# A change to a kernel

A Trainium2 kernel in raw Bass. Each change is traced through the code before it is run; then its result is given, and at the end why.

## The inputs

From the reference program:

~~~python
D_MODEL = 2048
BATCH = 1
SEQ = 256
DEPTH = 1
N_MIXERS = 3
EPS = 1e-6
PLE_DIM = 256
D_FF = -(-8 * D_MODEL // (3 * 256)) * 256
SB_HEAD_DIM = 128
SB_HEADS = D_MODEL // SB_HEAD_DIM
Q_BLOCK = 128
S5_GROUP = 16
S5_GROUPS = D_MODEL // S5_GROUP
S5_STATE = 64
S5_CHUNK = 128
ML_HEADS = 8
ML_QK_DIM = D_MODEL // ML_HEADS // 2
ML_V_DIM = D_MODEL // ML_HEADS
ML_NQK = ML_HEADS * ML_QK_DIM
ML_IN = 2 * ML_NQK + 2 * D_MODEL + 2 * ML_HEADS
ML_CHUNK = 128
N_SB = (DEPTH + 2) // N_MIXERS
N_S5 = (DEPTH + 1) // N_MIXERS
N_ML = DEPTH // N_MIXERS
kernel_name = "hybrid_sb_s5_mlstm_trunk"
_drawn_inputs = setup_inputs
def setup_inputs(seed: int = 0) -> dict:
    key = jax.random.key(seed)
    ks = iter(jax.random.split(key, 40))
    def nrm(shape, scale):
        return jax.random.normal(next(ks), shape, jnp.float32) * scale
    D = D_MODEL
    G, P, GS = S5_GROUPS, S5_STATE, S5_GROUP
    n_idx = jnp.arange(P, dtype=jnp.float32)
    f_bias = jnp.linspace(3.0, 6.0, ML_HEADS, dtype=jnp.float32)
    return {
        "x": nrm((BATCH, SEQ, D), 1.0),
        "p": nrm((DEPTH, BATCH, SEQ, PLE_DIM), 1.0),
        "norm_mix": 1.0 + nrm((DEPTH, D), 0.02),
        "norm_ffn": 1.0 + nrm((DEPTH, D), 0.02),
        "sb_w_in": nrm((N_SB, D, 3 * D), D ** -0.5),
        "sb_q_gain": 1.0 + nrm((N_SB, SB_HEAD_DIM), 0.02),
        "sb_k_gain": 1.0 + nrm((N_SB, SB_HEAD_DIM), 0.02),
        "sb_w_out": nrm((N_SB, D, D), D ** -0.5),
        "s5_w_in": nrm((N_S5, D, D), D ** -0.5),
        "s5_lam_re": -0.5 * jnp.exp(nrm((N_S5, G, P), 0.05)),
        "s5_lam_im": math.pi * n_idx + nrm((N_S5, G, P), 0.05),
        "s5_log_dt": jax.random.uniform(next(ks), (N_S5, G), jnp.float32, math.log(1e-3), math.log(1e-1)),
        "s5_b_re": nrm((N_S5, G, P, GS), (2 * GS) ** -0.5),
        "s5_b_im": nrm((N_S5, G, P, GS), (2 * GS) ** -0.5),
        "s5_c_re": nrm((N_S5, G, GS, P), (2 * P) ** -0.5),
        "s5_c_im": nrm((N_S5, G, GS, P), (2 * P) ** -0.5),
        "s5_d": nrm((N_S5, G, GS), 1.0),
        "s5_w_glu": nrm((N_S5, D, D), D ** -0.5),
        "s5_w_out": nrm((N_S5, D, D), D ** -0.5),
        "ml_w_in": nrm((N_ML, D, ML_IN), D ** -0.5),
        "ml_gate_bias": jnp.concatenate([jnp.zeros((ML_HEADS,), jnp.float32), f_bias])[None, :] + nrm((N_ML, 2 * ML_HEADS), 0.1),
        "ml_head_gain": 1.0 + nrm((N_ML, ML_HEADS, ML_V_DIM), 0.02),
        "ml_w_out": nrm((N_ML, D, D), D ** -0.5),
        "ffn_w_gate": nrm((DEPTH, D, D_FF), D ** -0.5),
        "ffn_w_up": nrm((DEPTH, D, D_FF), D ** -0.5),
        "ffn_w_down": nrm((DEPTH, D_FF, D), D_FF ** -0.5),
        "ple_norm": 1.0 + nrm((DEPTH, D), 0.02),
        "ple_w_gate": nrm((DEPTH, D, D), D ** -0.5),
        "ple_w_proj": nrm((DEPTH, PLE_DIM, D), PLE_DIM ** -0.5),
    }
def setup_inputs(seed=0):
    import zlib
    import numpy as np
    out = dict(_drawn_inputs(seed))
    spreads = {}
    factors = {'norm_mix': 4.145, 'norm_ffn': 4.869, 'sb_q_gain': 8.0, 'sb_k_gain': 8.0, 'ple_norm': 8.0}
    for name, (base, spread) in spreads.items():
        noise = np.random.default_rng([zlib.crc32(name.encode()), seed]).standard_normal(out[name].shape)
        drawn = base * np.exp(spread * noise) if base else spread * noise
        out[name] = __import__('jax').numpy.asarray(drawn.astype(out[name].dtype))
    for name, factor in factors.items():
        out[name] = (out[name] * factor).astype(out[name].dtype)
    return out
~~~

## The kernel

This version passes the check below. Parts that the changes do not touch are left out, as marked.

~~~python
import itertools
from contextlib import ExitStack
import numpy as np
import concourse.bass as bass
from concourse import mybir
F32 = mybir.dt.float32
F32R = mybir.dt.float32r
ACT = mybir.ActivationFunctionType
ALU = mybir.AluOpType
AX_X = mybir.AxisListType.X
P = 128
NT = 512
WARM = 5, 1, 4, 2
SPLIT = 3
SQUARES = {2: (0,), 3: (1,), 4: (2,), 5: (3,), 6: (4, 5), 7: (6, 7)}
RING = 4
EPS = 1e-6
ROW = 512
MASKED = -1e30
def trunk(nc, x_in, p_in, g_mix, g_ffn, w_in, g_q, g_k, w_o, w_gate, w_up, w_down, g_ple, w_pg, w_pp, out):
    _, SEQ, D = x_in.shape
    TB = SEQ // P
    KD = D // P
    FF = w_gate.shape[1]
    KF = FF // P
    KP = w_pp.shape[0] // P
    HD = g_q.shape[1]
    HEADS = D // HD
    HG = NT // HD
    GROUPS = HEADS // HG
    XN = D // NT
    FN = FF // NT
    CB = NT // P
    assert TB == 2 and HD == P and D % NT == 0 and FF % NT == 0 and KP == 2 and KD == 16 and HG == 4
    D_UNITS = [[2 * i, 2 * i + 1] for i in range(KD // 2)]
    F_UNITS = [[2 * i, 2 * i + 1] for i in range(KF // 2)]
    G_UNITS = D_UNITS
    DU, FU, EU = len(D_UNITS), len(F_UNITS), len(G_UNITS) + 1
    AU = 3 * DU
    CU = 2 * DU
    B_HEAD = [(t, D_UNITS[u]) for t in range(2) for u in range(6)] + [(t, D_UNITS[u]) for t in range(2) for u in (6, 7)]
    BH = len(B_HEAD)
    B_END = [B_HEAD.index((t, D_UNITS[7])) for t in range(2)]
    assert all(n % RING == 0 for n in (AU, CU, XN * FU, XN * EU, BH, DU))
    A0 = 0
    B0 = A0 + GROUPS * AU
    B2 = B0 + BH
    C0 = B2 + (XN - 2) * DU
    D0 = C0 + FN * CU
    E0 = D0 + XN * FU
    TA, TBO = 0, 3 * GROUPS
    TC = TBO + XN
    TD = TC + 2 * FN
    TE = TD + XN
    A_P0, A_P1 = 0, 0
    B_P0, B_P1 = 2 * GROUPS, GROUPS
    C_P0, C_P1 = B_P0 + 2, B_P1 + 2
    D_P0 = C_P0 + FN
    E_P0, E_P1 = D_P0 + XN, C_P1 + FN
    X_ROUNDS = KD // 2 + 1
    B_LEFT = [(0, B_P0 + 1), (1, B_P1 + 1), (0, B_P0 + 2), (1, B_P1 + 2)]
    SETS0 = X_ROUNDS + 2 * GROUPS
    SETS0_T0, SETS0_T1 = (X_ROUNDS + 1) // 2 + 2 * GROUPS, X_ROUNDS // 2
    C_SET, E_SET = 0, 1
    LAST = XN - 1
    F_TURN, H_TURN, P_TURN = 0, LAST, LAST + FN
    A_EVERY, B_EVERY = 3, 2
    R_AT, W_AT = 3, 6
    Q_TURN, Q_UNITS, Q_HI, Q_LO = 13, 6, 20, 21
    Q = 32
    QN = P // Q
    QUADRANTS = list(itertools.product(range(QN), range(QN)))
    TURN_AT, TURN_UNITS = 2, 5
    TURN_HI, TURN_LO = TURN_AT + TURN_UNITS + 1, TURN_AT + TURN_UNITS + 2
    B_ADD, B_TURN, B_UNITS, B_HI, B_LO = (0, 5, 11), (1, 7, 13), 4, (5, 11, 17), (6, 12, 18)
    with ExitStack() as ctx:
        def sb(name, shape, dt=F32, where=ctx):
            return where.enter_context(nc.sbuf_tensor(name, shape, dt, align_bytes=32))
        def row(name, shape, dt=F32, where=ctx):
            return where.enter_context(nc.sbuf_tensor(name, shape, dt, align_bytes=ROW))
        def sem(name):
            return ctx.enter_context(nc.semaphore(name))
        x = row("x", [P, TB, D])
        xT = [row("xT_hi", [P, KD, SEQ], F32R), row("xT_lo", [P, KD, SEQ], F32R)]
        pT = [row("pT_hi", [P, KP, SEQ], F32R), row("pT_lo", [P, KP, SEQ], F32R)]
        raw = row("raw", [P, RING, 2, NT])
        w_parts = [row("w_hi", [P, RING, 2, NT], F32R), row("w_lo", [P, RING, 2, NT], F32R)]
        stage = row("stage", [P, TB, NT])
        ident = row("ident", [P, P])
        junk = sb("junk", [P, NT])
        gains = sb("gains", [P, 3 * KD + 2])
        MIX, FFN, PLE, QG, KG = 0, KD, 2 * KD, 3 * KD, 3 * KD + 1
        x_ssq = sb("x_ssq", [P, XN, TB])
        pair_sum = sb("pair_sum", [P, 2, TB])
        mean_sq = sb("mean_sq", [P, TB])
        newton = sb("newton", [P, TB * HG])
        rstd = sb("rstd", [P, TB])
        rstd2 = sb("rstd2", [P, TB])
        head_ssq = sb("head_ssq", [P, TB * HG])
# ... lines 100 to 103 left out
            def at(name, shape, dt=F32):
                return sb(name, shape, dt, attention)
            def at_row(name, shape, dt=F32):
                return row(name, shape, dt, attention)
# ... lines 108 to 128 left out
        acc = [[ctx.enter_context(nc.psum_tensor(f"acc{i}{tb}", [P, NT], F32)) for tb in range(TB)] for i in range(2)]
        Z = ctx.enter_context(nc.psum_tensor("Z", [P, NT], F32))
        R = ctx.enter_context(nc.psum_tensor("R", [P, NT], F32))
        T = [ctx.enter_context(nc.psum_tensor(f"T{i}", [P, 2, SEQ], F32)) for i in range(2)]
        O = T[1]
        landed = [sem(f"landed{s}") for s in range(RING)]
        hi_ready = sem("hi_ready")
        lo_ready = sem("lo_ready")
        unit_used = sem("unit_used")
# ... lines 138 to 143 left out
        half_done = sem("half_done")
        acc_free = [[sem(f"acc_free{i}{tb}") for tb in range(TB)] for i in range(2)]
# ... lines 146 to 157 left out
        q_side_ready = sem("q_side_ready")
        q_hi_ready = sem("q_hi_ready")
        qT_ready = sem("qT_ready")
        side_ready = sem("side_ready")
        side_hi_ready = sem("side_hi_ready")
        side_lo_ready = sem("side_lo_ready")
        x_ssq_ready = sem("x_ssq_ready")
        rstd_ready = sem("rstd_ready")
        pool_step = sem("pool_step")
        squares_ready = sem("squares_ready")
        head_ssq_ready = sem("head_ssq_ready")
        head_ms_ready = sem("head_ms_ready")
        head_r_ready = sem("head_r_ready")
        z_ready = sem("z_ready")
        z_masked = sem("z_masked")
        act_step = sem("act_step")
        softplus_ready = sem("softplus_ready")
        z_free = sem("z_free")
        log_1m_ready = sem("log_1m_ready")
        neg_hi_ready = sem("neg_hi_ready")
        neg_lo_ready = sem("neg_lo_ready")
        rest_ready = sem("rest_ready")
        exponent_ready = sem("exponent_ready")
        weight_ready = sem("weight_ready")
        weight_hi_ready = sem("weight_hi_ready")
        weight_lo_ready = sem("weight_lo_ready")
        v_hi_ready = sem("v_hi_ready")
        o_ready = sem("o_ready")
        oT_hi_ready = sem("oT_hi_ready")
        oT_ready = sem("oT_ready")
        x_stored = sem("x_stored")
        sig_ready = sem("sig_ready")
        x_final = sem("x_final")
        out_done = sem("out_done")
        def left(eng, pair, tiles):
            for tb in range(TB):
                eng.wait_ge(acc_free[pair][tb], tiles)
        def rounds_of_set(k):
            return SETS0_T0 + k + 1, SETS0_T1 + k + 1
        def slot(u):
            return u % RING
        block = ctx.enter_context(nc.Block())
        @block.sync
        def _(sp):
            def load(U, u, blocks, columns):
                n = len(blocks)
                if not isinstance(U, int) or U >= RING:
                    sp.wait_ge(lo_ready, U - RING + 1)
                src = columns[blocks[0] * P:(blocks[0] + n) * P, :].rearrange("(k p) n -> p k n", p=P)
                sp.dma_start(raw[:, slot(u), 0:n, :], src).then_inc(landed[slot(u)], 16)
            def group(g, skip=0):
                for part in range(skip, 3):
                    columns = w_in[:, part * D:(part + 1) * D][:, bass.ts(g, NT)]
                    for u in range(DU):
                        load(A0 + g * AU + part * DU + u, part * DU + u, D_UNITS[u], columns)
            def load_x(r):
                columns = slice(2 * r * P, (2 * r + 2) * P)
                sp.dma_start(x[:, :, columns], x_in[0, :, columns].rearrange("(t p) n -> p t n", p=P)).then_inc(x_loaded[r], 16)
            def load_half(u, i, signal):
                block = D_UNITS[u][i]
                sp.dma_start(raw[:, slot(u), i, :], w_in[block * P:(block + 1) * P, 0:NT]).then_inc(signal, 16)
            def load_x_tile(t):
                for tb in range(TB):
                    sp.dma_start(x[:, tb, bass.ts(t, NT)], x_in[0, tb * P:(tb + 1) * P, bass.ts(t, NT)]).then_inc(x_loaded[2 * t + tb], 16)
            load_x(0)
            for u in range(DU):
                if u < SPLIT:
# ... lines 225 to 235 left out
                sp.dma_start(gain_rows[i * KD:(i + 1) * KD, :],
                             g[0, :].rearrange("(c p) -> c p", p=P)).then_inc(gains_loaded, 16)
            for i, g in enumerate((g_q, g_k)):
                sp.dma_start(gain_rows[2 * KD + i:2 * KD + i + 1, :], g).then_inc(gains_loaded, 16)
            sp.dma_start(p_sb[:, :, :], p_in[0, 0].rearrange("(t p) n -> p t n", p=P)).then_inc(p_loaded, 16)
            group(0, skip=1)
            with nc.Fori(1, GROUPS, engines=[mybir.EngineType.SP], hint_back_edge=True) as g:
                group(g)
            for u, (t, blocks) in enumerate(B_HEAD):
                load(B0 + u, u, blocks, w_o[:, t * NT:(t + 1) * NT])
            with nc.Fori(0, XN - 2, engines=[mybir.EngineType.SP], hint_back_edge=True) as n:
                for u in range(DU):
                    load(B2 + n * DU + u, u, D_UNITS[u], w_o[:, 2 * NT:][:, bass.ts(n, NT)])
            with nc.Fori(0, FN, engines=[mybir.EngineType.SP], hint_back_edge=True) as j:
                for part, w in enumerate((w_gate, w_up)):
                    for u in range(DU):
                        load(C0 + j * CU + part * DU + u, u, D_UNITS[u], w[:, bass.ts(j, NT)])
            for n in range(XN):
                for u in range(FU):
                    load(D0 + n * FU + u, n * FU + u, F_UNITS[u], w_down[:, bass.ts(n, NT)])
            def load_gate(n):
                for u, blocks in enumerate(G_UNITS):
                    load(E0 + n * EU + u, n * EU + u, blocks, w_pg[:, bass.ts(n, NT)])
                load(E0 + n * EU + EU - 1, n * EU + EU - 1, list(range(KP)), w_pp[:, bass.ts(n, NT)])
            def store_out(n):
                for tb in range(TB):
                    sp.wait_ge(x_final, n * TB + tb + 1)
                    sp.dma_start(out[0, tb * P:(tb + 1) * P, :][:, bass.ts(n, NT)],
                                 x[:, tb, bass.ts(n, NT)]).then_inc(out_done, 16)
            load_gate(0)
            for n in range(1, XN):
                load_gate(n)
                store_out(n - 1)
            store_out(XN - 1)
            sp.wait_ge(out_done, 16 * XN * TB)
        @block.gpsimd
        def _(pool):
            HALF_MS = TB * HG
            pool.memset(ident[:, :], 0.0).then_inc(zeroed, 1)
            pool.wait_ge(zeroed, 1)
            pool.affine_select(out=ident[:, :], in_=ident[:, :], compare_op=ALU.not_equal, fill=1.0,
                               base=0, pattern=[[-1, P]], channel_multiplier=1).then_inc(consts_ready, 1)
            pool.memset(masks[:, 0:2, :], 1.0).then_inc(zeroed, 1)
            pool.memset(unseen[:, :, :], 0.0).then_inc(zeroed, 1)
            pool.memset(minus_half[:, :], -0.5).then_inc(zeroed, 1)
            pool.wait_ge(zeroed, 4)
            pool.affine_select(out=masks[:, 0, :], in_=masks[:, 0, :], compare_op=ALU.is_gt, fill=0.0,
                               base=0, pattern=[[-1, P]], channel_multiplier=1).then_inc(consts_ready, 1)
            pool.affine_select(out=unseen[:, :, :], in_=unseen[:, :, :], compare_op=ALU.is_gt, fill=MASKED,
                               base=0, pattern=[[0, 2], [1, P]], channel_multiplier=-1).then_inc(consts_ready, 1)
            def inverse_root(r, ms, n, step, scale=1.0, last=None):
                t = newton[:, 0:n]
                pool.wait_ge(pool_step, step)
                pool.tensor_tensor(r, ms, minus_half[:, 0:n], ALU.pow).then_inc(pool_step, 1)
                pool.wait_ge(pool_step, step + 1)
                pool.tensor_tensor(t, r, r, ALU.mult).then_inc(pool_step, 1)
                pool.wait_ge(pool_step, step + 2)
                pool.tensor_tensor(t, t, ms, ALU.mult).then_inc(pool_step, 1)
                pool.wait_ge(pool_step, step + 3)
                pool.tensor_scalar(t, t, -0.5 * scale, 1.5 * scale, ALU.mult, ALU.add).then_inc(pool_step, 1)
                pool.wait_ge(pool_step, step + 4)
                pool.tensor_tensor(r, r, t, ALU.mult).then_inc(pool_step if last is None else last, 1)
            NORM_STEPS = 8
            HEAD_STEPS = 5
            def norm(which, step):
                pool.wait_ge(x_ssq_ready, XN * TB * (which + 1))
                pool.tensor_tensor(pair_sum[:, :, :], x_ssq[:, 0:2, :], x_ssq[:, 2:4, :], ALU.add).then_inc(pool_step, 1)
                pool.wait_ge(pool_step, step + 1)
                pool.tensor_tensor(mean_sq[:, :], pair_sum[:, 0, :], pair_sum[:, 1, :], ALU.add).then_inc(pool_step, 1)
                pool.wait_ge(pool_step, step + 2)
                pool.tensor_scalar(mean_sq[:, :], mean_sq[:, :], 1.0 / D, EPS, ALU.mult, ALU.add).then_inc(pool_step, 1)
                inverse_root(rstd[:, :], mean_sq[:, :], TB, step + 3)
                pool.wait_ge(pool_step, step + 8)
                pool.tensor_tensor(rstd2[:, :], rstd[:, :], rstd[:, :], ALU.mult).then_inc(rstd_ready, 1)
            def head_norm(n, scale, step, pair_before, tiles_before):
                pool.wait_ge(head_ms_ready, TB * (n + 1))
                pool.tensor_scalar(head_ms[:, :], head_ms[:, :], EPS, 1.0, ALU.add, ALU.mult).then_inc(pool_step, 1)
                left(pool, pair_before, tiles_before)
                inverse_root(head_r[:, :], head_ms[:, :], HALF_MS, step + 1, scale, head_r_ready)
            def store_x(t, pair, tiles):
                left(pool, pair, tiles)
                pool.tensor_copy(x[:, :, bass.ts(t, NT)], stage[:, :, :]).then_inc(x_stored, 1)
            norm(0, 0)
            def head_norms(g):
                head_norm(2 * g, HD ** -0.5, NORM_STEPS + 2 * g * HEAD_STEPS, 1, A_P1 + g)
                head_norm(2 * g + 1, 1.0, NORM_STEPS + (2 * g + 1) * HEAD_STEPS, 0, A_P0 + 2 * g + 1)
            for g in range(GROUPS):
                head_norms(g)
            heads_end = NORM_STEPS + 2 * GROUPS * HEAD_STEPS
            for t in range(XN):
                store_x(t, *B_LEFT[t])
            norm(1, heads_end)
            for t in range(0, XN):
                store_x(t, 0, D_P0 + t + 1)
            norm(2, heads_end + NORM_STEPS)
        @block.scalar
        def _(act):
# ... lines 333 to 335 left out
            def hi(U, u, n):
                act.wait_ge(landed[slot(u)], 16 * (U // RING + 1) if isinstance(U, int) else U * (16 // RING) + 16 - slot(u) * (16 // RING))
                if not isinstance(U, int) or U >= RING:
                    act.wait_ge(unit_used, U - RING + 1)
                act.activation(w_parts[0][:, slot(u), 0:n, :], raw[:, slot(u), 0:n, :], ACT.Copy).then_inc(hi_ready, 1)
            def turn_x(r):
                act.wait_ge(T_ready, r + 1)
                for k in range(2):
                    c = 2 * r + k
                    last = act.activation(xT[0][:, c, :], T[r % 2][:, k, :], ACT.Copy, scale=gains[:, MIX + c:MIX + c + 1])
                last.then_inc(turned_hi, 1)
            def square_input(i):
                t, tb = i // 2, i % 2
                for half in range(2):
                    act.wait_ge(x_loaded[2 * t + half], 16)
                act.wait_ge(x_ssq_ready, i)
                act.activation(junk[:, :], x[:, tb, t * NT:(t + 1) * NT], ACT.Square,
                               accum_out=x_ssq[:, t, tb:tb + 1]).then_inc(x_ssq_ready, 1)
            def first_units(u):
                if u == 0:
                    act.wait_ge(block_turned, 1)
                    act.activation(xT[0][:, 0, :], T[0][:, 0, :], ACT.Copy, scale=gains[:, MIX:MIX + 1]).then_inc(block_hi_ready, 1)
                else:
                    turn_x(u)
                act.wait_ge(half_landed[u], 16)
                act.activation(w_parts[0][:, slot(u), 0, :], raw[:, slot(u), 0, :], ACT.Copy).then_inc(half_hi_ready, 1)
                if u == 0:
                    act.wait_ge(T_ready, 1)
                    act.activation(xT[0][:, 1, :], R[:, 0:SEQ], ACT.Copy, scale=gains[:, MIX + 1:MIX + 2]).then_inc(turned_hi, 1)
                act.wait_ge(landed[slot(u)], 16)
                act.activation(w_parts[0][:, slot(u), 1, :], raw[:, slot(u), 1, :], ACT.Copy).then_inc(hi_ready, 1)
            def turn_tile(t, gain, k):
                for b in range(2):
                    act.wait_ge(T_ready, SETS0 + 2 * k + b + 1)
                    for i in range(2):
                        c = t * CB + 2 * b + i
                        last = act.activation(xT[0][:, bass.ds(c, 1), :].rearrange("p a s -> p (a s)"), T[b][:, i, :], ACT.Copy,
                                              scale=gains[:, bass.ds(gain + c, 1)])
                    last.then_inc(turned_hi, 1)
            def side_hi(k, t, gain):
                act.wait_ge(side_ready, k + 1)
                for i in range(CB):
                    c = t * CB + i
                    last = act.activation(xT[0][:, bass.ds(c, 1), :].rearrange("p a s -> p (a s)"), side[:, i, :], ACT.Copy,
                                          scale=gains[:, bass.ds(gain + c, 1)])
                last.then_inc(side_hi_ready, 1)
            def square_tile(t, pair, tiles, done):
                left(act, pair, tiles)
                for tb in range(TB):
                    act.wait_ge(x_ssq_ready, done * TB + tb)
                    act.activation(junk[:, :], stage[:, tb, :], ACT.Square,
                                   accum_out=x_ssq[:, bass.ds(t, 1), tb:tb + 1].rearrange("p a b -> p (a b)")).then_inc(x_ssq_ready, 1)
            def square_heads(U, tile, n, pair):
                act.wait_ge(head_ssq_ready, n)
                act.wait_ge(half_done, tile + 1)
                act.activation(squares[:, 0, :], acc[pair][0][:, :], ACT.Square)
                act.wait_ge(unit_used, U + 1)
                act.activation(squares[:, 1, :], acc[pair][1][:, :], ACT.Square).then_inc(squares_ready, 1)
            def turn_heads(to, gain, r, pair_of_heads):
                act.wait_ge(T_ready, X_ROUNDS + r + 1)
                act.activation(to[0][:, 2 * pair_of_heads:2 * pair_of_heads + 2, :], T[0][:, :, :], ACT.Copy,
                               scale=gains[:, gain:gain + 1]).then_inc(turned_hi, 1)
            def keep_v(g, U):
                for tb in range(TB):
                    if tb == 0:
                        act.wait_ge(half_done, 3 * g + 3)
                    else:
                        act.wait_ge(unit_used, U + 1)
                    act.activation(v[0][:, tb, :], acc[0][tb][:, :], ACT.Copy, scale=rstd[:, tb:tb + 1]).then_inc(v_hi_ready, 1)
            def softplus_of(h):
                act.wait_ge(z_masked, h + 1)
                act.wait_ge(z_free, h)
                act.activation(softplus[:, :], Z[:, 0:3 * P], ACT.Abs).then_inc(act_step, 1)
                act.wait_ge(act_step, 2 * h + 1)
                act.activation(softplus[:, :], softplus[:, :], ACT.Exp, scale=-1.0).then_inc(act_step, 1)
                act.wait_ge(act_step, 2 * h + 2)
                act.activation(softplus[:, :], softplus[:, :], ACT.Ln, bias=1.0).then_inc(softplus_ready, 1)
            def weights_of(h, i):
                act.wait_ge(exponent_ready, h + 1)
                act.activation(weight[i][:, :], weight[i][:, :], ACT.Exp).then_inc(weight_ready, 1)
                act.wait_ge(weight_ready, h + 1)
                act.activation(weight_parts[i % 2][0][:, :], weight[i][:, :], ACT.Copy).then_inc(weight_hi_ready, 1)
            def keep_o(h):
                act.wait_ge(o_ready, h + 1)
                act.activation(oT[0][:, bass.ds(h, 1), :].rearrange("p a s -> p (a s)"), O[:, 0, :], ACT.Copy).then_inc(oT_hi_ready, 1)
            def attend(u, g, every):
                for h in range(HG):
                    if u == every * h + W_AT + 3:
                        keep_o(g * HG + h)
                    if u == every * h + R_AT + 4:
                        weights_of(g * HG + h, h)
                    if u == every * h + 3:
                        softplus_of(g * HG + h)
            def group(g, first=False):
                U0 = A0 + g * AU
                for u in range(AU):
# ... lines 432 to 442 left out
                    if first and u == DU:
                        act.wait_ge(T_ready, X_ROUNDS)
                        act.activation(pT[0][:, :, :], T[0][:, :, :], ACT.Copy).then_inc(turned_hi, 1)
                    if first and u == DU + 5:
                        act.wait_ge(gains_ready, 2)
# ... lines 448 to 476 left out
            def hidden_hi(j):
                act.wait_ge(side_ready, H_TURN + j + 1)
                act.activation(hT[0][:, bass.ds(j * CB, CB), :], side[:, :, :], ACT.Copy).then_inc(side_hi_ready, 1)
            def gate_up(j, first=False):
                U0 = C0 + j * CU
                for u in range(CU):
# ... lines 483 to 492 left out
                    if u == DU + 2:
# ... lines 494 to 499 left out
                        for tb in range(TB):
                            if tb == 0:
                                act.wait_ge(half_done, TC + 2 * j + 1)
                            else:
                                act.wait_ge(unit_used, U0 + DU)
# ... lines 505 to 509 left out
            def down(n, first=False):
                for u in range(FU):
                    hi(D0 + n * FU + u, n * FU + u, 2)
                    if u == 3 and not first:
                        square_tile(n - 1, 0, D_P0 + n, 2 * XN + n - 1)
                    if u == TURN_HI:
                        if first:
                            hidden_hi(FN - 1)
                        else:
                            side_hi(P_TURN + n - 1, n - 1, PLE)
# ... lines 520 to 534 left out
            def embed(n, first=False):
                U0 = E0 + n * EU
                for u in range(EU):
                    hi(U0 + u, n * EU + u, 2)
                    if first and u == 3:
                        square_tile(XN - 1, 0, E_P0, 3 * XN - 1)
                    if first and u == 5:
                        turn_tile(XN - 1, PLE, E_SET)
                    if not first and u == 1:
                        gate_out(n - 1, U0 - 2)
# ... lines 545 to 549 left out
        def _(dve):
            def lo(U, u, n):
                dve.wait_ge(hi_ready, U + 1)
                dve.tensor_tensor(w_parts[1][:, slot(u), 0:n, :], raw[:, slot(u), 0:n, :],
                                  w_parts[0][:, slot(u), 0:n, :].bitcast(F32), ALU.subtract).then_inc(lo_ready, 1)
            def turn_block(c, gain, b, k):
                return dve.scalar_tensor_tensor(
                    out=xT[1][:, bass.ds(c, 1), :].rearrange("p a s -> p (a s)"), in0=T[b][:, k, :],
                    scalar=gains[:, bass.ds(gain + c, 1)],
                    in1=xT[0][:, bass.ds(c, 1), :].rearrange("p a s -> p (a s)").bitcast(F32),
                    op0=ALU.mult, op1=ALU.subtract)
            def turn_tile(t, gain, k):
                for b in range(2):
                    dve.wait_ge(turned_hi, SETS0 + 2 * k + b + 1)
                    turn_block(t * CB + 2 * b, gain, b, 0)
                    turn_block(t * CB + 2 * b + 1, gain, b, 1).then_inc(T_free[b], 1)
            def half_lo(u, i):
                return dve.tensor_tensor(w_parts[1][:, slot(u), i, :], raw[:, slot(u), i, :],
                                         w_parts[0][:, slot(u), i, :].bitcast(F32), ALU.subtract)
# ... lines 569 to 595 left out
            def norm_heads(n, pair, rounds, q_turned):
                dve.wait_ge(head_r_ready, n + 1)
                dve.wait_ge(T_ready, X_ROUNDS + rounds)
                dve.wait_ge(q_side_ready, q_turned)
                for tb in range(TB):
                    root = head_r[:, tb * HG:(tb + 1) * HG].unsqueeze(2).broadcast_to([P, HG, HD])
                    dve.scalar_tensor_tensor(out=normed[:, tb, :].rearrange("p (h d) -> p h d", d=HD),
                                             in0=acc[pair][tb][:, :].rearrange("p (h d) -> p h d", d=HD),
                                             scalar=rstd[:, tb:tb + 1], in1=root,
                                             op0=ALU.mult, op1=ALU.mult).then_inc(acc_free[pair][tb], 1)
            def turn_q(g, i):
                if i == 0:
                    left(dve, 0, A_P0 + 2 * g + 1)
                    dve.wait_ge(qT_ready, g)
                for a, b in QUADRANTS[i * QN * QN // Q_UNITS:(i + 1) * QN * QN // Q_UNITS]:
                    last = dve.transpose(
                        q_side[b * Q:(b + 1) * Q, :, :].rearrange("p h (t s) -> p t h s", t=TB)[:, :, :, a * Q:(a + 1) * Q],
                        normed[a * Q:(a + 1) * Q, :, :].rearrange("p t (h d) -> p t h d", d=HD)[:, :, :, b * Q:(b + 1) * Q])
                if i == Q_UNITS - 1:
                    last.then_inc(q_side_ready, 1)
            def turn_heads(to, gain, r, pair_of_heads):
                part = slice(2 * pair_of_heads, 2 * pair_of_heads + 2)
                dve.wait_ge(turned_hi, X_ROUNDS + r + 1)
                dve.scalar_tensor_tensor(out=to[1][:, part, :], in0=T[0][:, :, :], scalar=gains[:, gain:gain + 1],
                                         in1=to[0][:, part, :].bitcast(F32), op0=ALU.mult,
                                         op1=ALU.subtract).then_inc(T_free[0], 1)
            def keep_v(g):
                for tb in range(TB):
                    dve.wait_ge(v_hi_ready, TB * g + tb + 1)
                    dve.scalar_tensor_tensor(out=v[1][:, tb, :], in0=acc[0][tb][:, :], scalar=rstd[:, tb:tb + 1],
                                             in1=v[0][:, tb, :].bitcast(F32), op0=ALU.mult,
                                             op1=ALU.subtract).then_inc(acc_free[0][tb], 1)
            def mask_scores(u, g, every):
                for i in range(HG):
                    if u == every * i + 3:
                        h = g * HG + i
                        own = Z[:, 0:3 * P].rearrange("p (b q) -> p b q", q=P)[:, 0:3:2, :]
                        dve.wait_ge(z_ready, h + 1)
                        dve.tensor_tensor(own, own, unseen[:, :, :], ALU.add).then_inc(z_masked, 1)
            def log_terms(h, i):
                neg = neg_parts[i % 2]
                dve.wait_ge(softplus_ready, h + 1)
                dve.wait_ge(neg_lo_ready, h)
                dve.scalar_tensor_tensor(out=neg_log_1m[:, :], in0=Z[:, 0:3 * P], scalar=0.0, in1=softplus[:, :],
                                         op0=ALU.max, op1=ALU.add).then_inc(log_1m_ready, 1)
                dve.scalar_tensor_tensor(out=weight[i][:, :], in0=Z[:, 0:3 * P], scalar=0.0, in1=softplus[:, :],
                                         op0=ALU.min, op1=ALU.subtract).then_inc(z_free, 1)
# ... lines 643 to 647 left out
            def exponent(h, i):
                dve.wait_ge(rest_ready, h + 1)
                dve.wait_ge(z_free, h + 1)
                dve.tensor_tensor(weight[i][:, :], weight[i][:, :], R[:, 0:3 * P], ALU.subtract).then_inc(exponent_ready, 1)
            def weights_lo(h, i):
                dve.wait_ge(weight_hi_ready, h + 1)
                parts = weight_parts[i % 2]
                dve.tensor_tensor(parts[1][:, :], weight[i][:, :], parts[0][:, :].bitcast(F32),
                                  ALU.subtract).then_inc(weight_lo_ready, 1)
            def keep_o(h):
                dve.wait_ge(oT_hi_ready, h + 1)
                dve.tensor_tensor(oT[1][:, bass.ds(h, 1), :].rearrange("p a s -> p (a s)"), O[:, 0, :],
                                  oT[0][:, bass.ds(h, 1), :].rearrange("p a s -> p (a s)").bitcast(F32),
                                  ALU.subtract).then_inc(oT_ready, 1)
            def attend(u, g, every):
                for h in range(HG):
                    if u == every * h + W_AT + 3:
                        keep_o(g * HG + h)
                    if u == every * h + R_AT + 4:
                        weights_lo(g * HG + h, h)
                    if u == every * h + R_AT + 3:
                        exponent(g * HG + h, h)
                    if u == every * h + 3:
                        log_terms(g * HG + h, h)
            def group(g, first=False):
                U0 = A0 + g * AU
                for u in range(AU):
# ... lines 675 to 724 left out
            def add_residual(t, tile, U, pair, k, sides, stores):
# ... lines 726 to 729 left out
                for tb in range(TB):
                    if tb == 0:
                        dve.wait_ge(half_done, tile + 1)
                    else:
                        dve.wait_ge(unit_used, U + 1)
                    dve.tensor_tensor(stage[:, tb, :], acc[pair][tb][:, :], x[:, tb, bass.ts(t, NT)],
                                      ALU.add).then_inc(acc_free[pair][tb], 1)
            for u, (t, blocks) in enumerate(B_HEAD):
                mask_scores(u, GROUPS - 1, B_EVERY)
# ... lines 739 to 742 left out
            def turn_side(k, i, n, pair, tiles):
                if i == 0:
                    left(dve, pair, tiles)
                    dve.wait_ge(side_lo_ready, k)
                for a, b in QUADRANTS[i * QN * QN // n:(i + 1) * QN * QN // n]:
                    last = dve.transpose(
                        side[b * Q:(b + 1) * Q, :, :].rearrange("p c (t s) -> p t c s", t=TB)[:, :, :, a * Q:(a + 1) * Q],
                        stage[a * Q:(a + 1) * Q, :, :].rearrange("p t (c s) -> p t c s", s=P)[:, :, :, b * Q:(b + 1) * Q])
                if i == n - 1:
                    last.then_inc(side_ready, 1)
            def side_lo(k, t, gain):
                dve.wait_ge(side_hi_ready, k + 1)
                for i in range(CB):
                    c = t * CB + i
                    last = dve.scalar_tensor_tensor(
# ... lines 758 to 760 left out
                        op0=ALU.mult, op1=ALU.subtract)
                last.then_inc(side_lo_ready, 1)
            def tiles_of_b(step):
                for t in range(LAST):
                    if step == B_LO[t]:
                        side_lo(F_TURN + t, t, FFN)
                    if step == B_ADD[t]:
                        add_residual(t, TBO + t, (B0 + B_END[0], B0 + B_END[1], B2 + DU - 1)[t], B_LEFT[t][0], 0, F_TURN + t, t)
                    if B_TURN[t] <= step < B_TURN[t] + B_UNITS:
                        turn_side(F_TURN + t, step - B_TURN[t], B_UNITS, *B_LEFT[t])
# ... lines 771 to 773 left out
            def hidden_lo(j):
                dve.wait_ge(side_hi_ready, H_TURN + j + 1)
                dve.tensor_tensor(hT[1][:, bass.ds(j * CB, CB), :], side[:, :, :],
                                  hT[0][:, bass.ds(j * CB, CB), :].bitcast(F32), ALU.subtract).then_inc(side_lo_ready, 1)
            def hidden(j, u):
                if TURN_AT <= u < TURN_AT + TURN_UNITS:
                    turn_side(H_TURN + j, u - TURN_AT, TURN_UNITS, 1, C_P1 + j + 1)
                if u == TURN_LO:
                    hidden_lo(j)
            def times_up(j, U):
                for tb in range(TB):
                    dve.wait_ge(acc_free[0][tb], C_P0 + j + 1)
                    if tb == 0:
                        dve.wait_ge(half_done, TC + 2 * j + 2)
                    else:
                        dve.wait_ge(unit_used, U + 1)
                    dve.tensor_tensor(stage[:, tb, :], stage[:, tb, :], acc[1][tb][:, :], ALU.mult).then_inc(acc_free[1][tb], 1)
            def gate_up(j, first=False):
                U0 = C0 + j * CU
                for u in range(CU):
# ... lines 794 to 805 left out
                    if u == DU + 2:
                        for tb in range(TB):
                            dve.wait_ge(sig_ready, TB * j + tb + 1)
                            dve.scalar_tensor_tensor(out=stage[:, tb, :], in0=acc[0][tb][:, :], scalar=rstd2[:, tb:tb + 1],
                                                     in1=stage[:, tb, :], op0=ALU.mult, op1=ALU.mult).then_inc(acc_free[0][tb], 1)
            gate_up(0, first=True)
            for j in range(1, FN):
                gate_up(j)
            def down(n, first=False):
                for u in range(FU):
                    lo(D0 + n * FU + u, n * FU + u, 2)
# ... lines 817 to 823 left out
                    else:
                        if TURN_AT <= u < TURN_AT + TURN_UNITS:
                            turn_side(P_TURN + n - 1, u - TURN_AT, TURN_UNITS, 0, D_P0 + n)
                        if u == TURN_LO:
                            side_lo(P_TURN + n - 1, n - 1, PLE)
            down(0, first=True)
            for n in range(1, XN):
                down(n)
            def add_embedding(n, U):
                for tb in range(TB):
                    dve.wait_ge(acc_free[0][tb], E_P0 + n + 1)
                    if tb == 0:
                        dve.wait_ge(half_done, TE + 2 * n + 2)
                    else:
                        dve.wait_ge(unit_used, U + 1)
                    dve.tensor_tensor(stage[:, tb, :], stage[:, tb, :], acc[1][tb][:, :], ALU.mult).then_inc(acc_free[1][tb], 1)
                    dve.wait_ge(acc_free[1][tb], E_P1 + n + 1)
                    part = x[:, tb, bass.ts(n, NT)]
                    dve.tensor_tensor(part, part, stage[:, tb, :], ALU.add).then_inc(x_final, 1)
            def embed(n, first=False):
                U0 = E0 + n * EU
                for u in range(EU):
                    lo(U0 + u, n * EU + u, 2)
                    if u == 1:
                        if first:
                            add_residual(XN - 1, TD + XN - 1, E0 - 1, 0, E_SET, P_TURN + LAST, 2 * XN - 1)
                        else:
                            add_embedding(n - 1, U0 - 1)
                    if first and u == 5:
                        turn_tile(XN - 1, PLE, E_SET)
            embed(0, first=True)
            for n in range(1, XN):
                embed(n)
            add_embedding(XN - 1, E0 + XN * EU - 1)
        @block.tensor
        def _(pe):
            TERMS = ((0, 0), (0, 1), (1, 0))
            def products(U, u, parts, blocks, pair, start, stop, before):
                pe.wait_ge(lo_ready, U + 1)
                for tb in range(TB):
                    if start:
                        pe.wait_ge(acc_free[pair][tb], before)
                    for i, c in enumerate(blocks):
                        for n, (a, w) in enumerate(TERMS):
                            last = pe.matmul(acc[pair][tb][:, :], parts[a][:, c, tb * P:(tb + 1) * P],
                                             w_parts[w][:, slot(u), i, :],
                                             start=(start and i == 0 and n == 0),
                                             stop=(stop and i == len(blocks) - 1 and n == 2))
                    if tb == TB - 1:
                        last.then_inc(unit_used, 1)
                    elif stop:
                        last.then_inc(half_done, 1)
            def first_products(u):
                for i, c in enumerate(D_UNITS[u]):
                    if i == 0:
                        pe.wait_ge(half_lo_ready, u + 1)
                        if u == 0:
                            pe.wait_ge(block_ready, 1)
                        else:
                            pe.wait_ge(T_free[u % 2], u // 2 + 1)
                    else:
                        pe.wait_ge(lo_ready, u + 1)
                        if u == 0:
                            pe.wait_ge(T_free[0], 1)
                    for tb in range(TB):
                        for n, (a, w) in enumerate(TERMS):
                            last = pe.matmul(acc[0][tb][:, :], xT[a][:, c, tb * P:(tb + 1) * P], w_parts[w][:, slot(u), i, :],
                                             start=(u == 0 and i == 0 and n == 0), stop=False)
                last.then_inc(unit_used, 1)
            def turn(b, source, pairs, before):
                pe.wait_ge(T_free[b], before)
                for k in range(2):
                    for tb in range(TB):
                        last = pe.transpose(T[b][:, k, tb * P:(tb + 1) * P],
                                            source[:, tb, (pairs + k) * P:(pairs + k + 1) * P], ident[:, :])
                last.then_inc(T_ready, 1)
            def turn_stage(k, *stages):
                for pair, tiles in stages:
                    left(pe, pair, tiles)
                turn(0, stage, 0, SETS0_T0 + k)
                turn(1, stage, 2, SETS0_T1 + k)
            def three(out_ap, stationary, moving, start, stop):
                for n, (a, b) in enumerate(TERMS):
                    last = pe.matmul(out_ap, stationary[a], moving[b], start=(start and n == 0),
                                     stop=(stop and n == 2), skip_group_check=True)
                return last
            def scores(h, i, g):
# ... lines 911 to 917 left out
                three(Z[:, 2 * P:3 * P], [a[:, P:2 * P] for a in k], [a[:, P:2 * P] for a in q],
                      False, True).then_inc(z_ready, 1)
            def rest(h, i):
                pe.wait_ge(neg_lo_ready, h + 1)
                pe.wait_ge(exponent_ready, h)
                for n, part in enumerate(neg_parts[i % 2]):
                    pe.matmul(R[:, 0:3 * P], later[:, :], part[:, :], start=(n == 0), stop=False)
                    last = pe.matmul(R[:, P:2 * P], ones[:, :], part[:, 2 * P:3 * P], start=False, stop=(n == 1))
                last.then_inc(rest_ready, 1)
            def weigh(h, i, g):
                pe.wait_ge(weight_lo_ready, h + 1)
                left(pe, 0, A_P0 + 2 * (g + 1))
                pe.wait_ge(oT_ready, h)
                w = weight_parts[i % 2]
                head = slice(i * HD, (i + 1) * HD)
                three(O[:, 0, :], [a[:, 0, head] for a in v], [a[:, 0:2 * P] for a in w], True, False)
                three(O[:, 0, P:2 * P], [a[:, 1, head] for a in v], [a[:, 2 * P:3 * P] for a in w],
                      False, True).then_inc(o_ready, 1)
            def attend(u, g, every):
                for h in range(HG):
                    if u == every * h:
                        scores(g * HG + h, h, g)
                for h in range(HG):
                    if u == every * h + W_AT:
                        weigh(g * HG + h, h, g)
                    if u == every * h + R_AT:
                        rest(g * HG + h, h)
            def turn_input(r):
                if r < KD // 2:
                    for half in ((r,) if r < KD // 4 else (r - r % 2, r - r % 2 + 1)):
                        pe.wait_ge(x_loaded[half], 16)
                    turn(r % 2, x, 2 * r, r // 2)
                else:
                    pe.wait_ge(p_loaded, 16)
                    turn(0, p_sb, 0, r // 2)
            def group(g, first=False):
                U0 = A0 + g * AU
                for u in range(AU):
# ... lines 956 to 978 left out
            def keep_busy(n):
                for _ in range(n):
                    pe.matmul(acc[0][0][:, 0:P], ident[:, :], ident[:, :], start=True, stop=True)
# ... lines 982 to 986 left out
            for k, to in enumerate((T[0][:, 0, :], R[:, 0:SEQ])):
                for tb in range(TB):
                    last = pe.transpose(to[:, tb * P:(tb + 1) * P], x[:, tb, k * P:(k + 1) * P], ident[:, :])
                last.then_inc(T_ready if k else block_turned, 1)
            keep_busy(WARM[2])
            turn_input(1)
# ... lines 993 to 997 left out
            for u, (t, blocks) in enumerate(B_HEAD):
                attend(u, GROUPS - 1, B_EVERY)
                if blocks[-1] >= HEADS - HG:
                    pe.wait_ge(oT_ready, blocks[-1] + 1)
                products(B0 + u, u, oT, blocks, t, blocks[0] == 0, blocks[-1] == KD - 1, (B_P0, B_P1)[t])
            for n in range(XN - 2):
                pair, tiles = B_LEFT[n + 2]
                for u in range(DU):
                    products(B2 + n * DU + u, u, oT, D_UNITS[u], pair, u == 0, u == DU - 1, tiles - 1)
            def gate_up(j, first=False):
                for u in range(CU):
                    part, k = divmod(u, DU)
# ... lines 1010 to 1013 left out
                        if t < LAST:
                            pe.wait_ge(side_lo_ready, F_TURN + t + 1)
                        else:
                            pe.wait_ge(T_free[k % 2], rounds_of_set(C_SET)[k % 2])
                    products(C0 + j * CU + u, u, xT, D_UNITS[k], part, k == 0, k == DU - 1, (C_P0, C_P1)[part] + j)
            gate_up(0, first=True)
            with nc.Fori(1, FN, engines=[mybir.EngineType.PE], hint_back_edge=True) as j:
                gate_up(j)
            def down(n, first=False):
                for u in range(FU):
                    if first and u == 0:
                        pe.wait_ge(side_lo_ready, H_TURN + FN - 1)
                    if first and F_UNITS[u][0] == KF - CB:
                        pe.wait_ge(side_lo_ready, H_TURN + FN)
                    products(D0 + n * FU + u, n * FU + u, hT, F_UNITS[u], 0, u == 0, u == FU - 1, D_P0 + n)
            down(0, first=True)
            for n in range(1, XN):
                down(n)
            def embed(n, first=False):
                for u in range(EU):
                    U = E0 + n * EU + u
                    if first and u == 2:
                        turn_stage(E_SET, (0, E_P0))
                    if u < EU - 1:
                        if first:
                            t, b = divmod(G_UNITS[u][-1] // 2, 2)
                            if t < LAST:
                                pe.wait_ge(side_lo_ready, P_TURN + t + 1)
                            else:
                                pe.wait_ge(T_free[b], rounds_of_set(E_SET)[b])
                        products(U, n * EU + u, xT, G_UNITS[u], 0, u == 0, u == EU - 2, E_P0 + n)
                    else:
                        products(U, n * EU + u, pT, list(range(KP)), 1, True, True, E_P1 + n)
            embed(0, first=True)
            for n in range(1, XN):
                embed(n)
_INS = ["x", "p", "norm_mix", "norm_ffn", "sb_w_in", "sb_q_gain", "sb_k_gain", "sb_w_out",
        "ffn_w_gate", "ffn_w_up", "ffn_w_down", "ple_norm", "ple_w_gate", "ple_w_proj"]
_FLAT = ("sb_w_in", "sb_w_out", "ffn_w_gate", "ffn_w_up", "ffn_w_down", "ple_w_gate", "ple_w_proj")
def kernel(**inputs):
    import concourse.bacc as bacc
    from concourse.bass_utils import run_bass_kernel_spmd
    nc = bacc.Bacc("TRN2", target_bir_lowering=False, num_devices=1)
    arrays, args = {}, []
    for name in _INS:
        a = np.ascontiguousarray(inputs[name])
        if name in _FLAT:
            a = a.reshape(a.shape[1:])
        arrays[f"in_{name}"] = a
        args.append(nc.dram_tensor(f"in_{name}", a.shape, mybir.dt.from_np(a.dtype), kind="ExternalInput").ap())
    out = nc.dram_tensor("out_0", inputs["x"].shape, F32, kind="ExternalOutput").ap()
    trunk(nc, *args, out)
    r = run_bass_kernel_spmd(nc, [arrays], core_ids=[0])
    return r.results[0]["out_0"]
~~~

## The check

Each version is built for the chip and then run in the instruction-level simulator with its race detector on. The run must end, and the outputs must be finite and agree with the reference within bounds. A version can fail by a data race, a semaphore race, a deadlock, NaN or inf, wrong values, a read of memory that it has not written, or a refusal by the build. The simulator fills memory that was never written with NaN and refuses most reads of bytes that still belong to an earlier tile.

## Change 1, to the kernel above

~~~diff
--- before.py
+++ after.py
@@ -63,6 +63,7 @@
     SETS0_T0, SETS0_T1 = (X_ROUNDS + 1) // 2 + 2 * GROUPS, X_ROUNDS // 2
     C_SET, E_SET = 0, 1
     LAST = XN - 1
+    HALF = NT // 2
     F_TURN, H_TURN, P_TURN = 0, LAST, LAST + FN
     A_EVERY, B_EVERY = 3, 2
     R_AT, W_AT = 3, 6
@@ -188,6 +189,7 @@
         x_stored = sem("x_stored")
         sig_ready = sem("sig_ready")
         x_final = sem("x_final")
+        last_half_done = sem("last_half_done")
         out_done = sem("out_done")
         def left(eng, pair, tiles):
             for tb in range(TB):
@@ -266,8 +268,16 @@
             for n in range(1, XN):
                 load_gate(n)
                 store_out(n - 1)
-            store_out(XN - 1)
-            sp.wait_ge(out_done, 16 * XN * TB)
+            def store_last():
+                n, tb = XN - 1, TB - 1
+                sp.wait_ge(x_final, n * TB + 1)
+                sp.dma_start(out[0, 0:P, :][:, bass.ts(n, NT)], x[:, 0, bass.ts(n, NT)]).then_inc(out_done, 16)
+                for half in range(2):
+                    columns = slice(n * NT + half * HALF, n * NT + (half + 1) * HALF)
+                    sp.wait_ge(x_final, n * TB + 2 + half)
+                    sp.dma_start(out[0, tb * P:(tb + 1) * P, columns], x[:, tb, columns]).then_inc(out_done, 16)
+            store_last()
+            sp.wait_ge(out_done, 16 * (XN * TB + 1))
         @block.gpsimd
         def _(pool):
             HALF_MS = TB * HG
@@ -854,7 +864,27 @@
             embed(0, first=True)
             for n in range(1, XN):
                 embed(n)
-            add_embedding(XN - 1, E0 + XN * EU - 1)
+            def add_last_embedding(U):
+                n, tb = XN - 1, TB - 1
+                dve.wait_ge(acc_free[0][0], E_P0 + n + 1)
+                dve.wait_ge(half_done, TE + 2 * n + 2)
+                dve.tensor_tensor(stage[:, 0, :], stage[:, 0, :], acc[1][0][:, :], ALU.mult).then_inc(acc_free[1][0], 1)
+                dve.wait_ge(acc_free[1][0], E_P1 + n + 1)
+                part = x[:, 0, bass.ts(n, NT)]
+                dve.tensor_tensor(part, part, stage[:, 0, :], ALU.add).then_inc(x_final, 1)
+                dve.wait_ge(acc_free[0][tb], E_P0 + n + 1)
+                for half in range(2):
+                    if half == 0:
+                        dve.wait_ge(last_half_done, 1)
+                    else:
+                        dve.wait_ge(unit_used, U + 1)
+                    columns = slice(half * HALF, (half + 1) * HALF)
+                    dve.tensor_tensor(stage[:, tb, columns], stage[:, tb, columns], acc[1][tb][:, columns],
+                                      ALU.mult).then_inc(acc_free[1][tb], 1)
+                    dve.wait_ge(acc_free[1][tb], E_P1 + n + 1 + half)
+                    part = x[:, tb, n * NT + half * HALF:n * NT + (half + 1) * HALF]
+                    dve.tensor_tensor(part, part, stage[:, tb, columns], ALU.add).then_inc(x_final, 1)
+            add_last_embedding(E0 + XN * EU - 1)
         @block.tensor
         def _(pe):
             TERMS = ((0, 0), (0, 1), (1, 0))
@@ -1044,9 +1074,39 @@
                         products(U, n * EU + u, xT, G_UNITS[u], 0, u == 0, u == EU - 2, E_P0 + n)
                     else:
                         products(U, n * EU + u, pT, list(range(KP)), 1, True, True, E_P1 + n)
+            def last_tile():
+                n, blocks = XN - 1, G_UNITS[-1]
+                for u in range(EU - 2):
+                    products(E0 + n * EU + u, n * EU + u, xT, G_UNITS[u], 0, u == 0, False, E_P0 + n)
+                gate, embedding = E0 + n * EU + EU - 2, E0 + n * EU + EU - 1
+                def gate_half(tb):
+                    for i, c in enumerate(blocks):
+                        for m, (a, w) in enumerate(TERMS):
+                            last = pe.matmul(acc[0][tb][:, :], xT[a][:, c, tb * P:(tb + 1) * P],
+                                             w_parts[w][:, slot(n * EU + EU - 2), i, :],
+                                             start=False, stop=(i == len(blocks) - 1 and m == 2))
+                    return last
+                def embedding_part(tb, columns, start):
+                    for c in range(KP):
+                        for m, (a, w) in enumerate(TERMS):
+                            last = pe.matmul(acc[1][tb][:, columns], pT[a][:, c, tb * P:(tb + 1) * P],
+                                             w_parts[w][:, slot(n * EU + EU - 1), c, columns],
+                                             start=(start and c == 0 and m == 0), stop=(c == KP - 1 and m == 2),
+                                             skip_group_check=True)
+                    return last
+                pe.wait_ge(lo_ready, gate + 1)
+                gate_half(0).then_inc(half_done, 1)
+                pe.wait_ge(lo_ready, embedding + 1)
+                pe.wait_ge(acc_free[1][0], E_P1 + n)
+                embedding_part(0, slice(0, NT), True).then_inc(half_done, 1)
+                gate_half(1).then_inc(unit_used, 1)
+                pe.wait_ge(acc_free[1][1], E_P1 + n)
+                embedding_part(1, slice(0, HALF), True).then_inc(last_half_done, 1)
+                embedding_part(1, slice(HALF, NT), False).then_inc(unit_used, 1)
             embed(0, first=True)
-            for n in range(1, XN):
+            for n in range(1, XN - 1):
                 embed(n)
+            last_tile()
 _INS = ["x", "p", "norm_mix", "norm_ffn", "sb_w_in", "sb_q_gain", "sb_k_gain", "sb_w_out",
         "ffn_w_gate", "ffn_w_up", "ffn_w_down", "ple_norm", "ple_w_gate", "ple_w_proj"]
 _FLAT = ("sb_w_in", "sb_w_out", "ffn_w_gate", "ffn_w_up", "ffn_w_down", "ple_w_gate", "ple_w_proj")
~~~

### Trace

1. Diff inventory.
 - Constants: `HALF = NT // 2` = 256 columns.
 - Semaphores: new `last_half_done`.
 - Sync: `store_out(XN - 1)` becomes `store_last`, with one full store and two half-row stores of `x`; the final `out_done` wait becomes `16 * (XN * TB + 1)`.
 - Vector: `add_last_embedding` replaces the last `add_embedding`. It touches `stage`, `acc[1][0]`, `acc[1][1]`, `x`, `acc_free`, `x_final`.
 - Tensor: `last_tile` replaces `embed(3)`. It touches `acc[0]`, `acc[1]`, weight slots, `half_done`, `unit_used`, `last_half_done`.

2. Numbers. D = 2048, NT = 512, so XN = 4. G_UNITS has 8 units, EU = 9, and n = 3 for the last tile. The loop `for n in range(1, XN - 1)` runs 1 and 2, then `last_tile` covers 3, so no tile is skipped or repeated. Relative units are 27..35. The gate's last unit is 34 (slot 2) and the embedding unit is 35 (slot 3), matching the `n * EU + u` slots used by `load`, `hi` and `lo`.

3. Are the gate sums complete? Units 0..6 go through `products` with stop False and start at u = 0. `gate_half(tb)` adds blocks 14 and 15 with start False and three terms each, stopping on the last. Both halves of `acc[0]` receive all 16 blocks. The old call waited `lo_ready` for unit 34; `pe.wait_ge(lo_ready, gate + 1)` keeps that.

4. Do the counters keep their meaning? Units 0..6 post seven `unit_used`, `gate_half(1)` posts the eighth, and the final embedding part the ninth. `half_done` gets one from `gate_half(0)` (value TE + 2n + 1) and one from the embedding of tb 0 (TE + 2n + 2). The vector wait on `TE + 2 * n + 2` therefore sees tb 0's embedding. `unit_used >= U + 1`, with U the last unit, is met only by the final increment. All these increments come from one engine, whose matmuls complete in program order by the Trainium skill's TensorE page, so no other increment can meet them early.

5. Can the delayed `gate_half(1)` deadlock? It now follows `pe.wait_ge(lo_ready, embedding + 1)`. `lo` for unit 35 needs `hi` for 35, which needs `unit_used >= U - 3`, that is unit 31 and earlier finished. Those are already queued in front. In the printed loop head of the scalar `embed`, `hi` comes before any later work of that unit, and the vector `embed(3)` loop ends with its `lo` before `add_last_embedding`. The last `gate_out` call is in left-out lines; nothing is guessed about it. The wait `acc_free[1][tb] >= E_P1 + 3` is met by `add_embedding(2, ...)`, at u = 1 of vector `embed(3)`. No cycle appears among the printed lines.

6. Does the split accumulation in `acc[1][1]` give right numbers? The tile is [128, 512] fp32, 2048 bytes per partition, exactly one bank. The first part, columns 0:256, uses start on its first matmul, which clears the written bits for the whole bank (PSUM page of the Trainium skill). The second part has start False throughout. Its first matmul finds clear bits at 256:512 and overwrites; the next five add. The first part's data remains. Both parts read `w_parts[w][:, 3, c, columns]` and `pT`, written earlier. Values are sound.

7. `acc_free[1][1]` on the vector engine: its value is E_P1 + 3 before, E_P1 + 4 after the first half multiply, E_P1 + 5 after the second. The waits `E_P1 + n + 1 + half` are 4 and 5 above E_P1, so each add sees its own multiply. tb 0 waits for E_P1 + 4 on `acc_free[1][0]`, also exact. The gate values in `stage` sit behind `acc_free[0][tb] >= E_P0 + n + 1`, the same signal that `add_embedding` uses.

8. Stores. `x_final` is 6 after three tiles, then 7, 8, 9. `store_last` waits 7 for tb 0, 8 for columns 1536:1792, 9 for 1792:2048. The add of the second half writes other columns than the first half store reads. `out_done` has 3·2 + 3 = 9 DMAs, and the target is 16·9 = 144, all increments required. The half stores have 1024-byte rows over 128 partitions and stay inside `out`.

9. What separates the vector read of half 0 from the tensor write of half 1? The tensor queue is:
 `embedding_part(1, slice(0, HALF), True).then_inc(last_half_done, 1)`
 `embedding_part(1, slice(HALF, NT), False).then_inc(unit_used, 1)`
 There is no wait between them. The vector engine, after `dve.wait_ge(last_half_done, 1)`, multiplies with `acc[1][tb][:, columns]`, columns 0:256, in the same tile. The six second-half matmuls may run at that time. The bytes are disjoint: 0..1023 against 1024..2047 per partition. The bank and all four quadrants are the same.

10. Could an earlier signal order the pair? The vector read needs `acc_free[0][1]`, `last_half_done` and its own earlier work; none of these follows the second-half matmuls. The only signal after those is the final `unit_used`, awaited under `else`, after the half 0 read. In the other direction the tensor engine waits for no vector increment after `acc_free[1][1] >= E_P1 + n`. The pair is unordered both ways. The Trainium skill's PSUM page says a TensorE write together with a VectorE read on one bank and quadrant raises a collision even at disjoint columns, and asks for semaphores by bank. Elsewhere printed code keeps readers in another bank: `half_done` releases `acc[..][0]` while `acc[..][1]` is written, and the startup puts the second transposed block in `R` rather than in `T[0]`.

11. Is the overlap certain in time? The vector engine may first finish two 512-column operations on tb 0, so a real collision depends on timing. The missing order does not.

12. Forecast: the sums, counters and stores should hold. The fault expected first is the unordered PSUM bank sharing of `acc[1][1]`, with the vector engine reading half 0 against the tensor engine writing half 1. What remains uncertain is whether the detector judges by bank or by bytes; by bytes alone the version would pass.

Verdict before the run: it fails with a data race (chance of passing: 17 in 100).

### Result

The version failed with a data race.

~~~text
PsumBankConflict: PSUM bank conflict (core 0): DVE READ(acc11) and the earlier PE WRITE(acc11) both use PSUM bank 3, partitions 0-31, and nothing orders them: the earlier instruction is PE instruction #5496 and engine DVE is only synchronized with PE instructions through #5490.
Prior Instruction I-8451 :  PE Matmult out=[dt.float32@acc11_set+256:[[512, 128], [1, 256]]] in=[dt.float32r@w_hi_set+3840:[[4096, 128], [1, 256]], dt.float32r@pT_lo_set+384:[[512, 128], [1, 128]]] start_tensor_calc=False stop_tensor_calc=True tile_size=(128, 128) tile_position=(0, 0)  update:S[unit_used]++1
Current Instruction I-4831 : DVE TensorTensor wait:S[last_half_done]>=1 out=[dt.float32@stage_set+512:[[1024, 128], [1, 256]]] in=[dt.float32@stage_set+512:[[1024, 128], [1, 256]], dt.float32@acc11_set:[[512, 128], [1, 256]]] op=AluOpType.mult  update:S[acc_free11]++1
~~~

## Trying a fix

Steps 9 and 10 found this: `I-4831` reads `acc11`, columns 0:256, after #5490; `I-8451`, #5496, ends the six `acc11_set+256` matmuls in bank 3. The halves need separate banks. `Z`, idle after attention, keeps the early half-add; waiting for `unit_used` would undo it.

~~~diff
--- before.py
+++ after.py
@@ -880,5 +880,5 @@
                         dve.wait_ge(unit_used, U + 1)
                     columns = slice(half * HALF, (half + 1) * HALF)
-                    dve.tensor_tensor(stage[:, tb, columns], stage[:, tb, columns], acc[1][tb][:, columns],
+                    dve.tensor_tensor(stage[:, tb, columns], stage[:, tb, columns], (acc[1][tb], Z)[half][:, 0:HALF],
                                       ALU.mult).then_inc(acc_free[1][tb], 1)
                     dve.wait_ge(acc_free[1][tb], E_P1 + n + 1 + half)
@@ -1087,10 +1087,10 @@
                                              start=False, stop=(i == len(blocks) - 1 and m == 2))
                     return last
-                def embedding_part(tb, columns, start):
+                def embedding_part(to, tb, columns):
                     for c in range(KP):
                         for m, (a, w) in enumerate(TERMS):
-                            last = pe.matmul(acc[1][tb][:, columns], pT[a][:, c, tb * P:(tb + 1) * P],
+                            last = pe.matmul(to, pT[a][:, c, tb * P:(tb + 1) * P],
                                              w_parts[w][:, slot(n * EU + EU - 1), c, columns],
-                                             start=(start and c == 0 and m == 0), stop=(c == KP - 1 and m == 2),
+                                             start=(c == 0 and m == 0), stop=(c == KP - 1 and m == 2),
                                              skip_group_check=True)
                     return last
@@ -1099,9 +1099,9 @@
                 pe.wait_ge(lo_ready, embedding + 1)
                 pe.wait_ge(acc_free[1][0], E_P1 + n)
-                embedding_part(0, slice(0, NT), True).then_inc(half_done, 1)
+                embedding_part(acc[1][0][:, :], 0, slice(0, NT)).then_inc(half_done, 1)
                 gate_half(1).then_inc(unit_used, 1)
                 pe.wait_ge(acc_free[1][1], E_P1 + n)
-                embedding_part(1, slice(0, HALF), True).then_inc(last_half_done, 1)
-                embedding_part(1, slice(HALF, NT), False).then_inc(unit_used, 1)
+                embedding_part(acc[1][1][:, 0:HALF], 1, slice(0, HALF)).then_inc(last_half_done, 1)
+                embedding_part(Z[:, 0:HALF], 1, slice(HALF, NT)).then_inc(unit_used, 1)
             embed(0, first=True)
             for n in range(1, XN - 1):
~~~

During the first-half read the tensor engine now writes only `Z`, another bank, and `unit_used` still guards the second read. `Z` gets its own start, so its old sums are overwritten. Its attention readers precede the `oT_ready` and later `lo_ready` waits. No count or space changes. The remaining risks are a left-out late use of `Z` and a second fault, likely in the left-out `gate_out`; both look small. Chance of passing: 90 in 100.

The patched version passed the check.

The run confirms that the conflict on `acc11` is gone and that no second fault hid behind it; the patched version was not run on a chip. The patch cures the fault: it adds no wait and keeps both half-adds and half-stores, at the price of taking `Z` for the second half. That `Z` is idle after attention was taken partly on left-out lines; the passing run bears it out. `skip_group_check=True`, from the change, stays.

## Why change 1 failed

The deciding rule is to order engines by PSUM bank and quadrant, not by bytes; it comes from the message and from the Trainium skill's PSUM page. Before the change, `add_embedding` read `acc[1][1]` only after `unit_used >= U + 1`, behind every write to that tile.

A run on a chip could go wrong: the page reports `PSUM_COLLISION` and wrong read data even at disjoint columns. Whether the two overlap here depends on timing; not run.

The trace in hindsight. The forecast before the run was right, by the true cause. Steps 9 and 10 decided it and hold. Recounted: slots 2 and 3, `x_final` 7, 8 and 9, nine output DMAs in all for 144, and the `acc_free` values, all as stated. The result settles the doubt of step 12: the detector judges these two engines' accesses to PSUM by bank and partitions, not by bytes. Step 5 left the final `gate_out` call open because its lines are left out; the patched version passed with that call untouched. Step 11 rightly kept real overlap on a chip a matter of timing, and no run shows it.

To carry over. When a PSUM result is split so that a reader starts on one part while TensorE still writes the other, check that the parts lie in different banks (or quadrants); disjoint columns of one bank do not suffice. The same check holds for any two different engines among TensorE, VectorE and ScalarE whose accesses to one bank and quadrant nothing orders.
